# A change to a kernel

A Trainium2 kernel in Tile. Each change is traced through the code before it is run; then its result is given, and at the end why.

## The reference

~~~python
import math
import jax, jax.numpy as jnp
from jax import lax
import numpy as np
D_MODEL = 1024
BATCH = 1
SEQ = 256
DEPTH = 2
N_MIXERS = 2
N_SSD_LAYERS = (DEPTH + 1) // 2
N_SC_LAYERS = DEPTH // 2
RMS_EPS = 1e-5
D_FF = 2816
SSD_EXPAND = 2
SSD_D_INNER = SSD_EXPAND * D_MODEL
SSD_HEAD_DIM = 64
SSD_N_HEADS = SSD_D_INNER // SSD_HEAD_DIM
SSD_N_GROUPS = 4
SSD_HEADS_PER_GROUP = SSD_N_HEADS // SSD_N_GROUPS
SSD_D_STATE = 128
SSD_CONV_W = 4
SSD_CHUNK = 128
SSD_CONV_DIM = SSD_D_INNER + 2 * SSD_N_GROUPS * SSD_D_STATE
SSD_IN_DIM = SSD_D_INNER + SSD_CONV_DIM + SSD_N_HEADS
SSD_DT_MIN = 1e-3
SSD_DT_MAX = 1e-1
SC_CONV_W = 3
kernel_name = "hybrid_ssd_shortconv_macaron"
def rmsnorm(x, w):
    xf = x.astype(jnp.float32)
    inv = lax.rsqrt(jnp.mean(xf * xf, axis=-1, keepdims=True) + RMS_EPS)
    return (xf * inv).astype(x.dtype) * w
def swiglu(h, w_gate, w_up, w_down):
    return (jax.nn.silu(h @ w_gate) * (h @ w_up)) @ w_down
def causal_dwconv(u, w):
    k_w = w.shape[0]
    s = u.shape[1]
    upad = jnp.pad(u, ((0, 0), (k_w - 1, 0), (0, 0)))
    out = upad[:, 0:s] * w[0]
    for k in range(1, k_w):
        out = out + upad[:, k:k + s] * w[k]
    return out
def causal_decay(a_cs):
    t = a_cs.shape[-1]
    seg = a_cs[..., :, None] - a_cs[..., None, :]
    mask = jnp.tril(jnp.ones((t, t), dtype=bool))
    return jnp.exp(jnp.where(mask, seg, -jnp.inf))
def ssd_chunked(x, dt, a, bm, cm):
    b, s = x.shape[0], x.shape[1]
    nc = s // SSD_CHUNK
    G, E, P, L = SSD_N_GROUPS, SSD_HEADS_PER_GROUP, SSD_HEAD_DIM, SSD_CHUNK
    x_dt = x.astype(jnp.float32) * dt[..., None]
    xc = x_dt.reshape(b, nc, L, G, E, P)
    ac = (dt * a).reshape(b, nc, L, G, E).transpose(0, 3, 4, 1, 2)
    bc = bm.astype(jnp.float32).reshape(b, nc, L, G, SSD_D_STATE)
    cc = cm.astype(jnp.float32).reshape(b, nc, L, G, SSD_D_STATE)
    a_cs = jnp.cumsum(ac, axis=-1)
    lmat = causal_decay(a_cs)
    cb = jnp.einsum("bclgn,bcsgn->bgcls", cc, bc)
    y_diag = jnp.einsum("bgcls,bgecls,bcsgep->bclgep", cb, lmat, xc)
    decay_states = jnp.exp(a_cs[..., -1:] - a_cs)
    states = jnp.einsum("bclgn,bgecl,bclgep->bcgepn", bc, decay_states, xc)
    states = jnp.concatenate([jnp.zeros_like(states[:, :1]), states], axis=1)
    chunk_tot = jnp.pad(a_cs[..., -1], ((0, 0), (0, 0), (0, 0), (1, 0)))
    decay_chunk = causal_decay(jnp.cumsum(chunk_tot, axis=-1))
    new_states = jnp.einsum("bgezc,bcgepn->bzgepn", decay_chunk, states)
    prev_states = new_states[:, :-1]
    y_off = jnp.einsum("bclgn,bcgepn,bgecl->bclgep", cc, prev_states, jnp.exp(a_cs))
    return (y_diag + y_off).reshape(b, s, SSD_N_HEADS, P)
def ssd_mixer(h, w_in, conv_w, conv_b, dt_bias, a_log, d_skip, norm_w, w_out):
    b, s, _ = h.shape
    zxbcdt = h @ w_in
    z = zxbcdt[..., :SSD_D_INNER]
    xbc = zxbcdt[..., SSD_D_INNER:SSD_D_INNER + SSD_CONV_DIM]
    dt_raw = zxbcdt[..., SSD_D_INNER + SSD_CONV_DIM:]
    xbc = jax.nn.silu(causal_dwconv(xbc, conv_w) + conv_b)
    gn = SSD_N_GROUPS * SSD_D_STATE
    xs = xbc[..., :SSD_D_INNER].reshape(b, s, SSD_N_HEADS, SSD_HEAD_DIM)
    bm = xbc[..., SSD_D_INNER:SSD_D_INNER + gn].reshape(b, s, SSD_N_GROUPS, SSD_D_STATE)
    cm = xbc[..., SSD_D_INNER + gn:].reshape(b, s, SSD_N_GROUPS, SSD_D_STATE)
    dt = jax.nn.softplus(dt_raw.astype(jnp.float32) + dt_bias.astype(jnp.float32))
    a = -jnp.exp(a_log.astype(jnp.float32))
    y = ssd_chunked(xs, dt, a, bm, cm)
    y = y + xs.astype(jnp.float32) * d_skip.astype(jnp.float32)[:, None]
    y = y.reshape(b, s, SSD_D_INNER)
    g = y * jax.nn.silu(z.astype(jnp.float32))
    gg = g.reshape(b, s, SSD_N_GROUPS, SSD_D_INNER // SSD_N_GROUPS)
    gg = gg * lax.rsqrt(jnp.mean(gg * gg, axis=-1, keepdims=True) + RMS_EPS)
    g = gg.reshape(b, s, SSD_D_INNER).astype(h.dtype) * norm_w
    return g @ w_out
def shortconv_mixer(h, w_in, conv_w, w_out):
    bcu = h @ w_in
    bg = bcu[..., :D_MODEL]
    cg = bcu[..., D_MODEL:2 * D_MODEL]
    u = bcu[..., 2 * D_MODEL:]
    v = causal_dwconv(cg * u, conv_w)
    return (bg * v) @ w_out
def setup_inputs(seed: int = 0) -> dict:
    key = jax.random.key(seed)
    ks = jax.random.split(key, 20)
    f32 = jnp.float32
    nrm = lambda k, shape, fan_in: jax.random.normal(k, shape, f32) * (fan_in ** -0.5)
    x = jax.random.normal(ks[0], (BATCH, SEQ, D_MODEL), f32)
    norm_w = 1.0 + 0.01 * jax.random.normal(ks[1], (DEPTH, 3, D_MODEL), f32)
    ffn_w_gate = nrm(ks[2], (DEPTH, 2, D_MODEL, D_FF), D_MODEL)
    ffn_w_up = nrm(ks[3], (DEPTH, 2, D_MODEL, D_FF), D_MODEL)
    ffn_w_down = nrm(ks[4], (DEPTH, 2, D_FF, D_MODEL), D_FF)
    ssd_w_in = nrm(ks[5], (N_SSD_LAYERS, D_MODEL, SSD_IN_DIM), D_MODEL)
    ssd_conv_w = nrm(ks[6], (N_SSD_LAYERS, SSD_CONV_W, SSD_CONV_DIM), SSD_CONV_W)
    ssd_conv_b = 0.01 * jax.random.normal(ks[7], (N_SSD_LAYERS, SSD_CONV_DIM), f32)
    dt0 = jnp.exp(jax.random.uniform(ks[8], (N_SSD_LAYERS, SSD_N_HEADS), f32)
                  * (math.log(SSD_DT_MAX) - math.log(SSD_DT_MIN)) + math.log(SSD_DT_MIN))
    ssd_dt_bias = dt0 + jnp.log(-jnp.expm1(-dt0))
    ssd_a_log = jnp.log(jax.random.uniform(ks[9], (N_SSD_LAYERS, SSD_N_HEADS), f32, 1.0, 16.0))
    ssd_d = 1.0 + 0.1 * jax.random.normal(ks[10], (N_SSD_LAYERS, SSD_N_HEADS), f32)
    ssd_norm_w = 1.0 + 0.01 * jax.random.normal(ks[11], (N_SSD_LAYERS, SSD_D_INNER), f32)
    ssd_w_out = nrm(ks[12], (N_SSD_LAYERS, SSD_D_INNER, D_MODEL), SSD_D_INNER)
    sc_w_in = nrm(ks[13], (N_SC_LAYERS, D_MODEL, 3 * D_MODEL), D_MODEL)
    sc_conv_w = nrm(ks[14], (N_SC_LAYERS, SC_CONV_W, D_MODEL), SC_CONV_W)
    sc_w_out = nrm(ks[15], (N_SC_LAYERS, D_MODEL, D_MODEL), D_MODEL)
    final_norm_w = 1.0 + 0.01 * jax.random.normal(ks[16], (D_MODEL,), f32)
    return {"x": x, "norm_w": norm_w, "ffn_w_gate": ffn_w_gate, "ffn_w_up": ffn_w_up,
            "ffn_w_down": ffn_w_down, "ssd_w_in": ssd_w_in, "ssd_conv_w": ssd_conv_w,
            "ssd_conv_b": ssd_conv_b, "ssd_dt_bias": ssd_dt_bias, "ssd_a_log": ssd_a_log,
            "ssd_d": ssd_d, "ssd_norm_w": ssd_norm_w, "ssd_w_out": ssd_w_out,
            "sc_w_in": sc_w_in, "sc_conv_w": sc_conv_w, "sc_w_out": sc_w_out,
            "final_norm_w": final_norm_w}
def reference(x, norm_w, ffn_w_gate, ffn_w_up, ffn_w_down, ssd_w_in, ssd_conv_w, ssd_conv_b,
              ssd_dt_bias, ssd_a_log, ssd_d, ssd_norm_w, ssd_w_out, sc_w_in, sc_conv_w,
              sc_w_out, final_norm_w):
    for i in range(DEPTH):
        x = x + 0.5 * swiglu(rmsnorm(x, norm_w[i, 0]), ffn_w_gate[i, 0], ffn_w_up[i, 0], ffn_w_down[i, 0])
        h = rmsnorm(x, norm_w[i, 1])
        j = i // N_MIXERS
        if i % N_MIXERS == 0:
            mix = ssd_mixer(h, ssd_w_in[j], ssd_conv_w[j], ssd_conv_b[j], ssd_dt_bias[j],
                            ssd_a_log[j], ssd_d[j], ssd_norm_w[j], ssd_w_out[j])
        else:
            mix = shortconv_mixer(h, sc_w_in[j], sc_conv_w[j], sc_w_out[j])
        x = x + mix
        x = x + 0.5 * swiglu(rmsnorm(x, norm_w[i, 2]), ffn_w_gate[i, 1], ffn_w_up[i, 1], ffn_w_down[i, 1])
    return rmsnorm(x, final_norm_w)
_drawn_inputs = setup_inputs
def setup_inputs(seed=0):
    import zlib
    import numpy as np
    out = dict(_drawn_inputs(seed))
    spreads = {}
    factors = {'norm_w': 2.96,
     'ssd_conv_b': 4.222,
     'ssd_norm_w': 21.238,
     'final_norm_w': 32.724,
     'ssd_d': 8.0}
    for name, (base, spread) in spreads.items():
        noise = np.random.default_rng([zlib.crc32(name.encode()), seed]).standard_normal(out[name].shape)
        drawn = base * np.exp(spread * noise) if base else spread * noise
        out[name] = __import__('jax').numpy.asarray(drawn.astype(out[name].dtype))
    for name, factor in factors.items():
        out[name] = (out[name] * factor).astype(out[name].dtype)
    return out
~~~

## The kernel

This version passes the check below.

~~~python
from contextlib import ExitStack
import numpy as np
import concourse.bacc as bacc
import concourse.bass as bass
import concourse.tile as tile
from concourse import mybir
from concourse._compat import with_exitstack
from concourse.bass_utils import run_bass_kernel_spmd
F32 = mybir.dt.float32
F32R = mybir.dt.float32r
AF = mybir.ActivationFunctionType
ALU = mybir.AluOpType
P = 128
T = 256
D = 1024
DFF = 2816
KD = D // P
KF = DFF // P
NH = 32
DI = 2048
EPS = 1e-5
UNIT = 8 * P
C_NORM = 0
C_FINAL = C_NORM + 48
C_SSDN = C_FINAL + 8
C_CW = C_SSDN + 16
C_CB = C_CW + 96
C_SCW = C_CB + 24
C_DSK = C_SCW + 24
C_DTB = C_DSK + 16
C_ALOG = C_DTB + 32
C_ALL = C_ALOG + 32
def tile_order():
    o = []
    def col(a, c, ks, w=P):
        o.extend((a, k * P, c, w) for k in ks)
    def heads(cols, nk, last):
        for a, c in cols:
            col(a, c, range(nk - last))
        for a, c in cols:
            col(a, c, range(nk - last, nk))
    def ffn(i, j):
        g, u, d = f"gate{i}{j}", f"up{i}{j}", f"down{i}{j}"
        heads([(g, 0), (u, 0)], KD, 1)
        for m in range(1, KF):
            col(g, m * P, range(KD))
            col(u, m * P, range(KD))
        heads([(d, 0), (d, P)], KF, 2)
        for m in range(2, KD):
            col(d, m * P, range(KF))
    ffn(0, 0)
    s = "ssd_in"
    b0, c0 = DI + DI, DI + DI + 512
    heads([(s, b0), (s, c0)], KD, 1)
    col(s, DI + 3072, range(KD), NH)
    for g in range(1, 4):
        col(s, b0 + g * P, range(KD))
        col(s, c0 + g * P, range(KD))
    for step in SSD_STEPS:
        kind, h = step[0], int(step[1])
        if kind in "xz":
            col(s, (DI if kind == "x" else 0) + (2 * h + int(step[2])) * P, range(KD))
        if kind == "o":
            for k, m in out_order(h, int(step[2])):
                col("ssd_out", m * P, [k])
    ffn(0, 1)
    ffn(1, 0)
    s = "sc_in"
    heads([(s, 0), (s, D), (s, 2 * D)], KD, 1)
    for m in range(1, KD):
        for b in range(3):
            col(s, b * D + m * P, range(KD))
    heads([("sc_out", 0), ("sc_out", P)], KD, 1)
    for m in range(2, KD):
        col("sc_out", m * P, range(KD))
    ffn(1, 1)
    return o
SSD_STEPS = (
    "x00 c0 x01 z00 e0 z01 z10 c1 z11 x10 t0 x11 z20 e1 u0 z21 "
    "x20 y0 x21 d2 t1 z30 e2 z31 u1 "
    "x30 y1 x31 t2 z40 e3 z41 u2 n0 "
    "x40 y2 x41 c2 d3 t3 z50 e4 z51 u3 o00 "
    "x50 y3 o01 x51 t4 o02 z60 e5 z61 u4 n1 o03 "
    "x60 y4 x61 c3 t5 z70 e6 z71 u5 o10 "
    "x70 y5 x71 o11 t6 e7 n2 o12 u6 o13 t7 y6 o20 u7 o21 y7 o22 n3 o23 o30 o31 o32 o33"
).split()
def out_order(g, q):
    ks = range(4 * g, 4 * g + 4)
    if g < 3:
        return [(ks[q], m) for m in range(KD)]
    return [(k, m) for k in ks for m in (2 * q, 2 * q + 1)]
def units():
    us, cur, w, cap = [], [], 0, 2 * P
    for t in tile_order():
        if w + t[3] > cap:
            us.append(cur)
            cur, w = [], 0
            cap = 2 * P if len(us) < 4 else UNIT
        cur.append(t)
        w += t[3]
    us.append(cur)
    return us
class Weights:
    LOOK = 2
    RAW = 5
    def __init__(self, nc, pool, flat, us):
        self.nc, self.pool, self.flat, self.us = nc, pool, flat, us
        self.raw, self.parts = {}, {}
        self.loaded = self.split_to = self.cur = self.idx = 0
        self.off = 0
    def load(self):
        u = self.loaded
        w = sum(t[3] for t in self.us[u])
        r = self.pool.tile([P, UNIT], F32, tag="raw", name=f"raw{u}", bufs=self.RAW)
        src = self.flat[self.off : self.off + P * w].rearrange("(p c) -> p c", p=P)
        self.nc.sync.dma_start(r[:, :w], src)
        self.off += P * w
        self.raw[u] = (r, w)
        self.loaded += 1
    def split(self):
        u = self.split_to
        while self.loaded <= min(u + self.RAW - 1, len(self.us) - 1):
            self.load()
        r, w = self.raw.pop(u)
        hi = self.pool.tile([P, UNIT], F32R, tag="whi", name=f"whi{u}", bufs=self.LOOK + 2)
        lo = self.pool.tile([P, UNIT], F32R, tag="wlo", name=f"wlo{u}", bufs=self.LOOK + 2)
        self.nc.scalar.copy(hi[:, :w], r[:, :w])
        self.nc.vector.tensor_sub(lo[:, :w], r[:, :w], hi[:, :w].bitcast(F32))
        self.parts[u] = (hi, lo)
        self.split_to += 1
    def next(self, a, r0, c0):
        if self.idx == len(self.us[self.cur]):
            self.parts.pop(self.cur)
            self.cur += 1
            self.idx = 0
        while self.split_to <= min(self.cur + self.LOOK, len(self.us) - 1):
            self.split()
        u = self.us[self.cur]
        t = u[self.idx]
        assert t[:3] == (a, r0, c0), (t, a, r0, c0)
        o = sum(x[3] for x in u[: self.idx])
        self.idx += 1
        hi, lo = self.parts[self.cur]
        return hi[:, o : o + t[3]], lo[:, o : o + t[3]]
@with_exitstack
def trunk(ctx: ExitStack, tc: tile.TileContext, xT, flat, par, cst, out):
    nc = tc.nc
    vec, act, pe = nc.vector, nc.scalar, nc.tensor
    const = ctx.enter_context(tc.tile_pool(name="const", bufs=1))
    wp = ctx.enter_context(tc.tile_pool(name="wp", bufs=2))
    big = ctx.enter_context(tc.tile_pool(name="big", bufs=1))
    tmp = ctx.enter_context(tc.tile_pool(name="tmp", bufs=2))
    psum = ctx.enter_context(tc.tile_pool(name="psum", bufs=1, space=bass.MemoryType.PSUM))
    dram = ctx.enter_context(tc.tile_pool(name="dram", bufs=1, space=bass.MemoryType.DRAM))
    W = Weights(nc, wp, flat, units())
    x = const.tile([P, KD, T], F32, tag="x", name="x")
    pr = const.tile([P, C_ALL], F32, tag="pr", name="pr")
    cs = const.tile([P, 3, P], F32, tag="cs", name="cs")
    nc.scalar.dma_start(x[:, 0:4], xT[:, 0:4])
    nc.scalar.dma_start(pr, par)
    nc.scalar.dma_start(x[:, 4:8], xT[:, 4:8])
    nc.scalar.dma_start(cs, cst)
    ident, tri, tris = cs[:, 0], cs[:, 1], cs[:, 2]
    meanD = const.tile([P, P], F32, tag="meanD", name="meanD")
    vec.memset(meanD, 1.0 / D)
    meanG = const.tile([P, P], F32, tag="meanG", name="meanG")
    vec.memset(meanG, 1.0 / 512)
    epst = const.tile([P, 1], F32, tag="eps", name="eps")
    vec.memset(epst, EPS)
    def c(i):
        return pr[:, i : i + 1]
    n = [0]
    def nm(s):
        n[0] += 1
        return f"{s}_{n[0]}"
    def pair():
        return psum.tile([P, 2, 512], F32, tag="pp", name=nm("pp"), bufs=2)
    def single():
        return psum.tile([P, 512], F32, tag="ps", name=nm("ps"), bufs=4)
    def sb(tag, shape, bufs=2, dt=F32):
        return tmp.tile(shape, dt, tag=tag, name=nm(tag), bufs=bufs)
    def mm(ps, a, k, col, xs, first, last):
        hi, lo = W.next(a, k * P, col)
        if last:
            pe.matmul(ps[:, :T], lo, xs[:, 0], start=False, stop=False)
        pe.matmul(ps, hi, xs.rearrange("p a t -> p (a t)"), start=first, stop=last)
        if not last:
            pe.matmul(ps[:, :T], lo, xs[:, 0], start=False, stop=False)
    def mm3(ps, a, k, col, xs, first, last):
        hi, lo = W.next(a, k * P, col)
        pe.matmul(ps, hi, xs[:, 0], start=first, stop=False)
        pe.matmul(ps, hi, xs[:, 1], start=False, stop=False)
        pe.matmul(ps, lo, xs[:, 0], start=False, stop=last)
    def run(f, tgts, nk, xs, last=0):
        for lo_k, hi_k in ((0, nk - last), (nk - last, nk)):
            for ps, a, col in tgts:
                for k in range(lo_k, hi_k):
                    f(ps, a, k, col, xs[k], k == 0, k == nk - 1)
    def hilo(dst, src):
        act.copy(dst[:, 0], src)
        vec.tensor_sub(dst[:, 1], src, dst[:, 0].bitcast(F32))
    st = {}
    def feed(m, widx):
        xm = x[:, m]
        if widx is not None:
            w = c(C_NORM + widx * 8 + m)
            t = big.tile([P, 2, T], F32R, tag="xhl", name=nm("xhl"), bufs=KD)
            act.activation(t[:, 0], xm, AF.Copy, scale=w)
            vec.scalar_tensor_tensor(
                t[:, 1], xm, w, t[:, 0].bitcast(F32), op0=ALU.mult, op1=ALU.subtract
            )
            st.setdefault("xhl", []).append(t)
        if m == 0:
            s = st["sq"] = sb("sqs", [P, T], 2)
            act.activation(s, xm, AF.Square)
        else:
            q = sb("sq", [P, T], 2)
            act.activation(q, xm, AF.Square)
            vec.tensor_add(st["sq"], st["sq"], q)
    def rms_inv(mean, sq):
        ps = single()
        pe.matmul(ps[:, :T], mean, sq, start=True, stop=True)
        r = sb("rt", [P, T], 1)
        act.activation(r, ps[:, :T], AF.Sqrt, bias=epst)
        v = sb("inv", [P, T], 2)
        vec.reciprocal(v, r)
        return v
    def residual(m, ps, scale, widx):
        xm = x[:, m]
        t = sb("u4", [P, T], 2)
        vec.scalar_tensor_tensor(t, ps[:, T:], scale, xm, op0=ALU.mult, op1=ALU.add)
        vec.scalar_tensor_tensor(xm, ps[:, :T], scale, t, op0=ALU.mult, op1=ALU.add)
        feed(m, widx)
    def both(a):
        return a.unsqueeze(1).broadcast_to([P, 2, T])
    def ffn(i, j, nxt):
        xs = st.pop("xhl")
        sq = st.pop("sq")
        g, u, d = f"gate{i}{j}", f"up{i}{j}", f"down{i}{j}"
        acts = []
        inv = None
        for m in range(KF):
            pp = pair()
            run(mm, [(pp[:, 0], g, m * P), (pp[:, 1], u, m * P)], KD, xs, 1 if m == 0 else 0)
            if m == 0:
                inv = rms_inv(meanD, sq)
            pb = sb("t2a", [P, 2, T], 2)
            act.copy(pb, pp[:, :, T:])
            s = sb("t2b", [P, 2, T], 3)
            vec.tensor_add(s, pp[:, :, :T], pb)
            vec.tensor_mul(s, s, both(inv))
            sg = sb("u3", [P, T], 2)
            act.activation(sg, s[:, 0], AF.Silu)
            vec.tensor_mul(sg, sg, s[:, 1])
            t = big.tile([P, 2, T], F32R, tag="blk", name=nm("ac"), bufs=KF)
            hilo(t, sg)
            acts.append(t)
        project(d, KF, acts, 2, 0.5, nxt)
    def project(a, nk, ins, last, scale, nxt, head=2):
        ps = [single() for _ in range(head)]
        run(mm, [(ps[m], a, m * P) for m in range(head)], nk, ins, last)
        for m in range(head):
            residual(m, ps[m], scale, nxt)
        for m in range(head, KD):
            p1 = single()
            run(mm, [(p1, a, m * P)], nk, ins)
            residual(m, p1, scale, nxt)
    def ssd(nxt):
        xs = st.pop("xhl")
        sq = st.pop("sq")
        ea = sb("ea", [P, NH], 1)
        act.activation(ea, pr[:, C_ALOG : C_ALOG + NH], AF.Exp)
        cw = sb("cw", [P, 120], 1)
        vec.tensor_scalar_mul(cw, pr[:, C_CW : C_CW + 120], 0.5)
        def conv_silu(dst, u, ct):
            a = sb("u2", [P, T], 3)
            def w(k):
                return cw[:, ct * 4 + k : ct * 4 + k + 1]
            act.activation(a, u, AF.Identity, bias=cw[:, 96 + ct : 97 + ct], scale=w(3))
            for sh in (1, 2, 3):
                vec.scalar_tensor_tensor(
                    a[:, sh:], u[:, : T - sh], w(3 - sh), a[:, sh:], op0=ALU.mult, op1=ALU.add
                )
            th = sb("u3", [P, T], 2)
            act.activation(th, a, AF.Tanh)
            vec.scalar_tensor_tensor(dst, th, 1.0, a, op0=ALU.add, op1=ALU.mult)
        b0, c0 = 2 * DI, 2 * DI + 512
        bT = [sb(f"bT{g}", [P, T], 1) for g in range(4)]
        cT = [sb(f"cT{g}", [P, T], 1) for g in range(4)]
        cbm = [sb(f"cbm{g}", [P, 2, P], 1) for g in range(4)]
        bk = [sb(f"bk{g}", [P, P], 1) for g in range(4)]
        raw = [None] * 4
        def bc(g):
            pp = pair()
            run(
                mm3,
                [(pp[:, 0, :T], "ssd_in", b0 + g * P), (pp[:, 1, :T], "ssd_in", c0 + g * P)],
                KD, xs, 1 if g == 0 else 0,
            )
            return pp
        def bc_norm(g, pp):
            raw[g] = sb("bc", [P, 2, T], 3)
            vec.tensor_mul(raw[g], pp[:, :, :T], both(inv))
        def bc_conv(g):
            conv_silu(bT[g], raw[g][:, 0], 16 + g)
            conv_silu(cT[g], raw[g][:, 1], 20 + g)
        def renorm(m):
            f = sb("u1", [P, T], 3)
            vec.tensor_mul(f, x[:, m], inv)
            w = c(C_NORM + 8 + m)
            t = big.tile([P, 2, T], F32R, tag="blk", name=nm("xn"), bufs=KF)
            act.activation(t[:, 0], f, AF.Copy, scale=w)
            vec.scalar_tensor_tensor(
                t[:, 1], f, w, t[:, 0].bitcast(F32), op0=ALU.mult, op1=ALU.subtract
            )
            return t
        def dt_path():
            pt = single()
            for b in range(2):
                pe.transpose(pt[:, b * NH : (b + 1) * NH], db[:NH, b * P : (b + 1) * P], ident[:NH, :NH])
            v, e, s, z, q, dt = (sb(f"dt{k}", [P, 2, NH], 1) for k in range(6))
            vec.tensor_add(
                v,
                pt[:, : 2 * NH].rearrange("p (b h) -> p b h", b=2),
                pr[:, C_DTB : C_DTB + NH].unsqueeze(1).broadcast_to([P, 2, NH]),
            )
            vec.scalar_tensor_tensor(e, v, -1.0, v, op0=ALU.mult, op1=ALU.max)
            act.activation(e, e, AF.Exp, scale=-1.0)
            vec.tensor_scalar_add(s, e, 2.0)
            vec.reciprocal(s, s)
            vec.tensor_mul(s, e, s)
            vec.tensor_mul(z, s, s)
            vec.tensor_scalar_mul(q, z, 1.0 / 15)
            for k in (13, 11, 9, 7, 5, 3):
                vec.scalar_tensor_tensor(q, q, 1.0 / k, z, op0=ALU.add, op1=ALU.mult)
            vec.scalar_tensor_tensor(q, q, 1.0, s, op0=ALU.add, op1=ALU.mult)
            vec.tensor_scalar_max(v, v, 0.0)
            vec.scalar_tensor_tensor(dt, q, 2.0, v, op0=ALU.mult, op1=ALU.add)
            ac = sb("ac", [P, 2, NH], 1)
            vec.scalar_tensor_tensor(
                ac, dt, -1.0, ea.unsqueeze(1).broadcast_to([P, 2, NH]), op0=ALU.mult, op1=ALU.mult
            )
            return dt, ac
        def decay_path(dt, ac):
            pa = single()
            pe.matmul(pa[:, : 2 * NH], tri, ac.rearrange("p b h -> p (b h)"), start=True, stop=True)
            pe.matmul(pa[:, 2 * NH : 3 * NH], tris, ac[:, 0], start=True, stop=True)
            pc = single()
            for b in range(2):
                pe.matmul(pc[:NH, b * P : (b + 1) * P], ac[:, b], tri, start=True, stop=True)
            at = sb("at", [P, T], 1)
            act.copy(at[:NH], pc[:NH, :T])
            ad = dram.tile([NH, T], F32, tag="ad", name="ad")
            nc.scalar.dma_start(ad, at[:NH])
            acs = sb("acs", [P, 2, NH], 1)
            vec.tensor_copy(acs, pa[:, : 2 * NH].rearrange("p (b h) -> p b h", b=2))
            dd = sb("dd", [P, NH], 1)
            act.activation(dd, pa[:, 2 * NH : 3 * NH], AF.Exp)
            vec.tensor_mul(dd, dd, dt[:, 0])
            return acs, dd, ad
        def cb_path(g):
            pcb = single()
            for ch in range(2):
                sl = slice(ch * P, (ch + 1) * P)
                pe.matmul(pcb[:, sl], bT[g][:, sl], cT[g][:, sl], start=True, stop=True)
            pe.transpose(pcb[:, T : T + P], bT[g][:, :P], ident)
            vec.tensor_mul(
                cbm[g],
                pcb[:, :T].rearrange("p (b t) -> p b t", b=2),
                tri.unsqueeze(1).broadcast_to([P, 2, P]),
            )
            act.copy(bk[g], pcb[:, T : T + P])
        pp = bc(0)
        inv = rms_inv(meanD, sq)
        pdt = single()
        run(mm, [(pdt[:NH], "ssd_in", DI + 3072)], KD, xs)
        db = sb("db", [P, T], 1)
        act.copy(db[:NH], pdt[:NH, T:])
        vec.tensor_add(db[:NH], pdt[:NH, :T], db[:NH])
        vec.tensor_mul(db[:NH], db[:NH], inv[:NH])
        bc_norm(0, pp)
        pp = bc(1)
        xn = [renorm(m) for m in range(4)]
        bc_norm(1, pp)
        with tc.high_priority(offset=400):
            dt, ac = dt_path()
        pp = bc(2)
        xn += [renorm(m) for m in range(4, 8)]
        with tc.high_priority(offset=400):
            acs, dd, ad = decay_path(dt, ac)
        bc_norm(2, pp)
        bc_conv(0)
        pp = bc(3)
        bc_conv(1)
        bc_norm(3, pp)
        xh, zh, gp = {}, {}, {}
        xdt, xdec, mt, ce, acb, state = {}, {}, {}, {}, {}, {}
        outs = [None] * 16
        def bcast(h):
            a = acb[h] = sb("acb", [P, 4, T], 2)
            nc.scalar.dma_start(a, ad[4 * h : 4 * h + 4].partition_broadcast(P))
        def do_x(h, e):
            if e == 0:
                xh[h] = big.tile([P, 2, T], F32, tag="blk", name=nm("xs"), bufs=KF)
            ps = single()
            run(mm3, [(ps[:, :T], "ssd_in", DI + (2 * h + e) * P)], KD, xn)
            conv_silu(xh[h][:, e], ps[:, :T], 2 * h + e)
        def do_z(h, e):
            if e == 0:
                zh[h] = big.tile([P, 2, T], F32, tag="blk", name=nm("zs"), bufs=KF)
            ps = single()
            run(mm3, [(ps[:, :T], "ssd_in", (2 * h + e) * P)], KD, xn)
            th = sb("u3", [P, T], 2)
            act.activation(th, ps[:, :T], AF.Tanh, scale=0.5)
            vec.scalar_tensor_tensor(zh[h][:, e], th, 1.0, ps[:, :T], op0=ALU.add, op1=ALU.mult)
        def do_t(h):
            pt = single()
            for ch in range(2):
                for e in range(2):
                    pe.transpose(
                        pt[:, ch * T + e * P : ch * T + (e + 1) * P],
                        xh[h][:, e, ch * P : (ch + 1) * P],
                        ident,
                    )
            ptv = pt.rearrange("p (c h q) -> p c h q", c=2, h=4)
            hs = slice(4 * h, 4 * h + 4)
            a = xdt[h] = sb("t2a", [P, 2, 4, 64], 2)
            for ch in range(2):
                for q in range(4):
                    act.activation(
                        a[:, ch, q], ptv[:, ch, q], AF.Copy, scale=dt[:, ch, 4 * h + q : 4 * h + q + 1]
                    )
            b = xdec[h] = sb("xdec", [P, 4, 64], 2)
            vec.tensor_mul(b, ptv[:, 0], dd[:, hs].unsqueeze(2).broadcast_to([P, 4, 64]))
        def do_e(h):
            g = h // 2
            a = acb[h]
            e = mt[h] = sb("mt", [P, 4, T], 2)
            for q in range(4):
                for ch in range(2):
                    sl = slice(ch * P, (ch + 1) * P)
                    hd = 4 * h + q
                    vec.tensor_scalar(
                        e[:, q, sl], a[:, q, sl], acs[:, ch, hd : hd + 1], 0.0,
                        op0=ALU.subtract, op1=ALU.min,
                    )
            act.activation(e, e, AF.Exp)
            vec.tensor_mul(
                e, e, cbm[g].rearrange("p b t -> p (b t)").unsqueeze(1).broadcast_to([P, 4, T])
            )
            f = ce[h] = sb("t2b", [P, 4, P], 3)
            act.activation(f, a[:, :, P:], AF.Exp)
            vec.tensor_mul(f, f, cT[g][:, P:].unsqueeze(1).broadcast_to([P, 4, P]))
            if h + 2 < 8:
                bcast(h + 2)
        def do_u(h):
            ps = single()
            pe.matmul(
                ps[:, :T], bk[h // 2], xdec[h].rearrange("p h q -> p (h q)"), start=True, stop=True
            )
            s = state[h] = sb("state", [P, T], 2)
            act.copy(s, ps[:, :T])
        def do_y(h):
            g = h // 2
            s = state[h]
            py = single()
            for ch in range(2):
                for e in range(2):
                    for b in range(2):
                        hd = 2 * e + b
                        o = py[64 * b : 64 * b + 64, e * T + ch * P : e * T + (ch + 1) * P]
                        pe.matmul(
                            o, xdt[h][:, ch, hd], mt[h][:, hd, ch * P : (ch + 1) * P],
                            start=True, stop=ch == 0,
                        )
                        if ch == 1:
                            pe.matmul(
                                o, s[:, hd * 64 : (hd + 1) * 64], ce[h][:, hd], start=False, stop=True
                            )
            for e in range(2):
                m = 2 * h + e
                y = sb("u4", [P, T], 2)
                vec.scalar_tensor_tensor(
                    y, xh[h][:, e], c(C_DSK + m), py[:, e * T : (e + 1) * T], op0=ALU.mult, op1=ALU.add
                )
                z = zh[h][:, e]
                vec.scalar_tensor_tensor(z, y, 0.5, z, op0=ALU.mult, op1=ALU.mult)
                if m % 4 == 0:
                    gp[g] = sb("gsq", [P, T], 2)
                    act.activation(gp[g], z, AF.Square)
                else:
                    q = sb("sq", [P, T], 2)
                    act.activation(q, z, AF.Square)
                    nc.gpsimd.tensor_add(gp[g], gp[g], q)
        def group_norm(g):
            iv = rms_inv(meanG, gp[g])
            for m in range(4 * g, 4 * g + 4):
                z = zh[m // 2][:, m % 2]
                f = sb("u4", [P, T], 2)
                vec.scalar_tensor_tensor(f, z, c(C_SSDN + m), iv, op0=ALU.mult, op1=ALU.mult)
                if g < 2:
                    t = big.tile([P, 2, T], F32R, tag="xhl", name=nm("gn"), bufs=KD)
                else:
                    t = big.tile([P, 2, T], F32R, tag="blk", name=nm("gn"), bufs=KF)
                outs[m] = t
                hilo(t, f)
        acc = []
        def do_o(g, q):
            if not acc:
                acc.extend([pair(), pair()])
            for k, m in out_order(g, q):
                hi, lo = W.next("ssd_out", k * P, m * P)
                o = acc[m // 4][:, m % 4 // 2, m % 2 * T : (m % 2 + 1) * T]
                xk = outs[k]
                pe.matmul(o, hi, xk[:, 0], start=k == 0 and m % 2 == 0, stop=False)
                pe.matmul(o, hi, xk[:, 1], start=False, stop=False)
                pe.matmul(o, lo, xk[:, 0], start=False, stop=k == 15 and m % 2 == 1)
                if k == 15 and m % 2 == 1:
                    for mm_ in (m - 1, m):
                        xm = x[:, mm_]
                        o = acc[m // 4][:, m % 4 // 2, mm_ % 2 * T : (mm_ % 2 + 1) * T]
                        vec.tensor_add(xm, o, xm)
                        feed(mm_, nxt)
        bcast(0)
        bcast(1)
        todo = {
            "x": do_x, "z": do_z, "t": do_t, "e": do_e, "u": do_u, "y": do_y, "n": group_norm,
            "c": cb_path, "d": bc_conv, "o": do_o,
        }
        for step in SSD_STEPS:
            todo[step[0]](*map(int, step[1:]))
    def shortconv(nxt):
        xs = st.pop("xhl")
        sq = st.pop("sq")
        outs = []
        inv = inv2 = None
        for m in range(KD):
            ps = [single() for _ in range(3)]
            run(mm3, [(ps[b][:, :T], "sc_in", b * D + m * P) for b in range(3)], KD, xs, 1 if m == 0 else 0)
            if m == 0:
                inv = rms_inv(meanD, sq)
                inv2 = sb("inv2", [P, T], 1)
                vec.tensor_mul(inv2, inv, inv)
            q = sb("u1", [P, T], 3)
            act.copy(q, ps[1][:, :T])
            vec.tensor_mul(q, ps[2][:, :T], q)
            vec.tensor_mul(q, q, inv2)
            v = sb("u2", [P, T], 3)
            def w(k):
                return c(C_SCW + m * 3 + k)
            act.activation(v, q, AF.Copy, scale=w(2))
            for sh in (1, 2):
                vec.scalar_tensor_tensor(
                    v[:, sh:], q[:, : T - sh], w(2 - sh), v[:, sh:], op0=ALU.mult, op1=ALU.add
                )
            vec.tensor_mul(v, ps[0][:, :T], v)
            vec.tensor_mul(v, v, inv)
            t = big.tile([P, 2, T], F32R, tag="blk", name=nm("sv"), bufs=KF)
            hilo(t, v)
            outs.append(t)
        project("sc_out", KD, outs, 1, 1.0, nxt)
    for m in range(KD):
        feed(m, 0)
    ffn(0, 0, 1)
    ssd(2)
    ffn(0, 1, 3)
    ffn(1, 0, 4)
    shortconv(5)
    ffn(1, 1, None)
    inv = rms_inv(meanD, st.pop("sq"))
    for m in range(KD):
        o = sb("u5", [P, T], 2)
        vec.scalar_tensor_tensor(o, x[:, m], c(C_FINAL + m), inv, op0=ALU.mult, op1=ALU.mult)
        nc.sync.dma_start(out[m * P : (m + 1) * P], o)
def per_channel(a):
    a = np.asarray(a, np.float32)
    t = a.shape[-1] // P
    return a.reshape(-1, t, P).transpose(2, 0, 1)
def kernel(**inputs):
    z = {k: np.asarray(v) for k, v in inputs.items()}
    src = {"ssd_in": z["ssd_w_in"][0], "ssd_out": z["ssd_w_out"][0],
           "sc_in": z["sc_w_in"][0], "sc_out": z["sc_w_out"][0]}
    for i in range(2):
        for j in range(2):
            src[f"gate{i}{j}"] = z["ffn_w_gate"][i, j]
            src[f"up{i}{j}"] = z["ffn_w_up"][i, j]
            src[f"down{i}{j}"] = z["ffn_w_down"][i, j]
    us = units()
    flat = np.empty(sum(P * t[3] for u in us for t in u), np.float32)
    o = 0
    for u in us:
        w = sum(t[3] for t in u)
        blk = flat[o : o + P * w].reshape(P, w)
        cc = 0
        for a, r0, c0, wd in u:
            blk[:, cc : cc + wd] = src[a][r0 : r0 + P, c0 : c0 + wd]
            cc += wd
        o += P * w
    xT = np.ascontiguousarray(z["x"][0].reshape(T, KD, P).transpose(2, 1, 0))
    par = np.concatenate(
        [
            per_channel(z["norm_w"]).reshape(P, 48),
            per_channel(z["final_norm_w"]).reshape(P, 8),
            per_channel(z["ssd_norm_w"]).reshape(P, 16),
            per_channel(z["ssd_conv_w"]).transpose(0, 2, 1).reshape(P, 96),
            per_channel(z["ssd_conv_b"]).reshape(P, 24),
            per_channel(z["sc_conv_w"]).transpose(0, 2, 1).reshape(P, 24),
            per_channel(np.repeat(z["ssd_d"][0], 64)).reshape(P, 16),
            np.broadcast_to(z["ssd_dt_bias"], (P, NH)),
            np.broadcast_to(z["ssd_a_log"], (P, NH)),
        ],
        axis=1,
    )
    par = np.ascontiguousarray(par)
    i = np.arange(P)
    cst = np.stack(
        [i[:, None] == i[None], i[:, None] <= i[None], i[:, None] > i[None]], axis=1
    ).astype(np.float32)
    arrays = {"xT": xT, "flat": flat, "par": par, "cst": cst}
    nc = bacc.Bacc("TRN2", target_bir_lowering=False, num_devices=1)
    args = [
        nc.dram_tensor(k, a.shape, mybir.dt.from_np(a.dtype), kind="ExternalInput").ap()
        for k, a in arrays.items()
    ]
    out = nc.dram_tensor("out", (D, T), F32, kind="ExternalOutput").ap()
    with tile.TileContext(nc) as tc:
        trunk(tc, *args, out)
    r = run_bass_kernel_spmd(nc, [arrays], core_ids=[0])
    return np.ascontiguousarray(np.asarray(r.results[0]["out"]).T).reshape(1, T, D)
~~~

## The check

Each version is built for the chip and then run in the instruction-level simulator with its race detector on. The run must end, and the outputs must be finite and agree with the reference within bounds. A version can fail by a data race, a semaphore race, a deadlock, NaN or inf, wrong values, a read of memory that it has not written, or a refusal by the build. The simulator fills memory that was never written with NaN and refuses most reads of bytes that still belong to an earlier tile. Tile gives a tile its slot at its first write; tiles of one tag take their slots in the order in which the code first writes them, while other ready work may be reordered; a deadlock over slots is found when the kernel is built. The race detector takes semaphore waits and drains, with what follows from them, as order. Queue order serves between TensorE's matmuls and transposes, except in the row-tile case below; on another engine it does not order a compute instruction's write after an earlier compute instruction's read, whatever the distance. It also counts as data races, when nothing orders them, two engines on one PSUM bank and 32-partition quadrant, reads included; two matmuls from different row tiles of one tiling mode into one bank and quadrant; and two Pool instructions in which different Q7 cores both read or both write the same 16 partitions, the cores being counted from each operand's start partition. A wait on an engine's compute instruction covers its earlier compute instructions. Most reads of SBUF or PSUM bytes last written under another tensor's name are refused, padding included.

## Change 1, to the kernel above

~~~diff
--- before.py
+++ after.py
@@ -76,14 +76,14 @@
     ffn(1, 1)
     return o
 SSD_STEPS = (
-    "x00 c0 x01 z00 e0 z01 z10 c1 z11 x10 t0 x11 z20 e1 u0 z21 "
-    "x20 y0 x21 d2 t1 z30 e2 z31 u1 "
-    "x30 y1 x31 t2 z40 e3 z41 u2 n0 "
-    "x40 y2 x41 c2 d3 t3 z50 e4 z51 u3 o00 "
-    "x50 y3 o01 x51 t4 o02 z60 e5 z61 u4 n1 o03 "
-    "x60 y4 x61 c3 t5 z70 e6 z71 u5 o10 "
-    "x70 y5 x71 o11 t6 e7 n2 o12 u6 o13 t7 y6 o20 u7 o21 y7 o22 n3 o23 o30 o31 o32 o33"
+    "d0 d1 x00 x01 z00 x10 x11 c0 z01 d2 x20 x21 t0 c1 x30 x31 z10 d3 x40 x41 t1 z11 x50 x51 c2 "
+    "x60 x61 c3 x70 x71 "
+    "e0 e1 z20 u0 z21 y0 t2 z30 e2 u1 z31 y1 t3 z40 e3 u2 n0 z41 y2 t4 z50 e4 u3 z51 y3 t5 o00 "
+    "e5 o01 u4 n1 z60 y4 t6 o02 e6 z61 u5 o03 y5 t7 z70 e7 o10 u6 n2 z71 o11 y6 o12 u7 o13 o20 "
+    "y7 o21 o22 n3 o23 o30 o31 o32 o33"
 ).split()
+SILU_TILES = 4
+RELU_HEADS = 2
 def out_order(g, q):
     ks = range(4 * g, 4 * g + 4)
     if g < 3:
@@ -163,8 +163,10 @@
     ident, tri, tris = cs[:, 0], cs[:, 1], cs[:, 2]
     meanD = const.tile([P, P], F32, tag="meanD", name="meanD")
     vec.memset(meanD, 1.0 / D)
-    meanG = const.tile([P, P], F32, tag="meanG", name="meanG")
-    vec.memset(meanG, 1.0 / 512)
+    ones = const.tile([P, 2], F32, tag="ones", name="ones")
+    vec.memset(ones, 1.0)
+    mhalf = const.tile([P, 2], F32, tag="mhalf", name="mhalf")
+    vec.memset(mhalf, -0.5)
     epst = const.tile([P, 1], F32, tag="eps", name="eps")
     vec.memset(epst, EPS)
     def c(i):
@@ -225,6 +227,22 @@
         v = sb("inv", [P, T], 2)
         vec.reciprocal(v, r)
         return v
+    def tok_inv(scale, sq):
+        ps = single()
+        for b in range(2):
+            pe.matmul(
+                ps[:, 2 * b : 2 * b + 2], sq[:, b * P : (b + 1) * P], ones, start=True, stop=True
+            )
+        v = sb("tv", [P, 2], 2)
+        act.activation(v, ps[:, 0:4:2], AF.Identity, bias=epst, scale=scale)
+        nc.gpsimd.tensor_tensor(v, v, mhalf, op=ALU.pow)
+        q = single()
+        for b in range(2):
+            pe.matmul(
+                q[:, b * P : (b + 1) * P], v[:, b : b + 1].broadcast_to([P, P]), ident,
+                start=True, stop=True,
+            )
+        return q[:, :T]
     def residual(m, ps, scale, widx):
         xm = x[:, m]
         t = sb("u4", [P, T], 2)
@@ -270,20 +288,16 @@
         sq = st.pop("sq")
         ea = sb("ea", [P, NH], 1)
         act.activation(ea, pr[:, C_ALOG : C_ALOG + NH], AF.Exp)
-        cw = sb("cw", [P, 120], 1)
-        vec.tensor_scalar_mul(cw, pr[:, C_CW : C_CW + 120], 0.5)
         def conv_silu(dst, u, ct):
             a = sb("u2", [P, T], 3)
             def w(k):
-                return cw[:, ct * 4 + k : ct * 4 + k + 1]
-            act.activation(a, u, AF.Identity, bias=cw[:, 96 + ct : 97 + ct], scale=w(3))
+                return c(C_CW + ct * 4 + k)
+            act.activation(a, u, AF.Identity, bias=c(C_CB + ct), scale=w(3))
             for sh in (1, 2, 3):
                 vec.scalar_tensor_tensor(
                     a[:, sh:], u[:, : T - sh], w(3 - sh), a[:, sh:], op0=ALU.mult, op1=ALU.add
                 )
-            th = sb("u3", [P, T], 2)
-            act.activation(th, a, AF.Tanh)
-            vec.scalar_tensor_tensor(dst, th, 1.0, a, op0=ALU.add, op1=ALU.mult)
+            act.activation(dst, a, AF.Silu)
         b0, c0 = 2 * DI, 2 * DI + 512
         bT = [sb(f"bT{g}", [P, T], 1) for g in range(4)]
         cT = [sb(f"cT{g}", [P, T], 1) for g in range(4)]
@@ -371,7 +385,8 @@
             )
             act.copy(bk[g], pcb[:, T : T + P])
         pp = bc(0)
-        inv = rms_inv(meanD, sq)
+        inv = sb("inv", [P, T], 2)
+        act.copy(inv, tok_inv(1.0 / D, sq))
         pdt = single()
         run(mm, [(pdt[:NH], "ssd_in", DI + 3072)], KD, xs)
         db = sb("db", [P, T], 1)
@@ -389,9 +404,7 @@
         with tc.high_priority(offset=400):
             acs, dd, ad = decay_path(dt, ac)
         bc_norm(2, pp)
-        bc_conv(0)
         pp = bc(3)
-        bc_conv(1)
         bc_norm(3, pp)
         xh, zh, gp = {}, {}, {}
         xdt, xdec, mt, ce, acb, state = {}, {}, {}, {}, {}, {}
@@ -410,9 +423,13 @@
                 zh[h] = big.tile([P, 2, T], F32, tag="blk", name=nm("zs"), bufs=KF)
             ps = single()
             run(mm3, [(ps[:, :T], "ssd_in", (2 * h + e) * P)], KD, xn)
-            th = sb("u3", [P, T], 2)
-            act.activation(th, ps[:, :T], AF.Tanh, scale=0.5)
-            vec.scalar_tensor_tensor(zh[h][:, e], th, 1.0, ps[:, :T], op0=ALU.add, op1=ALU.mult)
+            z = zh[h][:, e]
+            if 2 * h + e < SILU_TILES:
+                act.activation(z, ps[:, :T], AF.Silu)
+            else:
+                th = sb("u3", [P, T], 2)
+                act.activation(th, ps[:, :T], AF.Tanh, scale=0.5)
+                vec.scalar_tensor_tensor(z, th, 1.0, ps[:, :T], op0=ALU.add, op1=ALU.mult)
         def do_t(h):
             pt = single()
             for ch in range(2):
@@ -423,7 +440,6 @@
                         ident,
                     )
             ptv = pt.rearrange("p (c h q) -> p c h q", c=2, h=4)
-            hs = slice(4 * h, 4 * h + 4)
             a = xdt[h] = sb("t2a", [P, 2, 4, 64], 2)
             for ch in range(2):
                 for q in range(4):
@@ -431,7 +447,10 @@
                         a[:, ch, q], ptv[:, ch, q], AF.Copy, scale=dt[:, ch, 4 * h + q : 4 * h + q + 1]
                     )
             b = xdec[h] = sb("xdec", [P, 4, 64], 2)
-            vec.tensor_mul(b, ptv[:, 0], dd[:, hs].unsqueeze(2).broadcast_to([P, 4, 64]))
+            for q in range(4):
+                act.activation(
+                    b[:, q], ptv[:, 0, q], AF.Copy, scale=dd[:, 4 * h + q : 4 * h + q + 1]
+                )
         def do_e(h):
             g = h // 2
             a = acb[h]
@@ -440,11 +459,17 @@
                 for ch in range(2):
                     sl = slice(ch * P, (ch + 1) * P)
                     hd = 4 * h + q
-                    vec.tensor_scalar(
-                        e[:, q, sl], a[:, q, sl], acs[:, ch, hd : hd + 1], 0.0,
-                        op0=ALU.subtract, op1=ALU.min,
-                    )
-            act.activation(e, e, AF.Exp)
+                    if q < RELU_HEADS:
+                        act.activation(
+                            e[:, q, sl], a[:, q, sl], AF.Relu, bias=acs[:, ch, hd : hd + 1], scale=-1.0
+                        )
+                    else:
+                        vec.tensor_scalar(
+                            e[:, q, sl], a[:, q, sl], acs[:, ch, hd : hd + 1], 0.0,
+                            op0=ALU.subtract, op1=ALU.min,
+                        )
+            act.activation(e[:, :RELU_HEADS], e[:, :RELU_HEADS], AF.Exp, scale=-1.0)
+            act.activation(e[:, RELU_HEADS:], e[:, RELU_HEADS:], AF.Exp)
             vec.tensor_mul(
                 e, e, cbm[g].rearrange("p b t -> p (b t)").unsqueeze(1).broadcast_to([P, 4, T])
             )
@@ -484,7 +509,10 @@
                     y, xh[h][:, e], c(C_DSK + m), py[:, e * T : (e + 1) * T], op0=ALU.mult, op1=ALU.add
                 )
                 z = zh[h][:, e]
-                vec.scalar_tensor_tensor(z, y, 0.5, z, op0=ALU.mult, op1=ALU.mult)
+                if m < SILU_TILES:
+                    vec.tensor_mul(z, y, z)
+                else:
+                    vec.scalar_tensor_tensor(z, y, 0.5, z, op0=ALU.mult, op1=ALU.mult)
                 if m % 4 == 0:
                     gp[g] = sb("gsq", [P, T], 2)
                     act.activation(gp[g], z, AF.Square)
@@ -493,7 +521,7 @@
                     act.activation(q, z, AF.Square)
                     nc.gpsimd.tensor_add(gp[g], gp[g], q)
         def group_norm(g):
-            iv = rms_inv(meanG, gp[g])
+            iv = tok_inv(1.0 / 512, gp[g])
             for m in range(4 * g, 4 * g + 4):
                 z = zh[m // 2][:, m % 2]
                 f = sb("u4", [P, T], 2)
~~~

### Trace

1. The hunks, in order.
- `SSD_STEPS` is reordered: all x steps come early, and `d0 d1` join the list. `SILU_TILES = 4` and `RELU_HEADS = 2` are new.
- Constants: `meanG` goes; `ones` and `mhalf`, each [P,2], arrive.
- `tok_inv`: two tiles of tag `ps`, one of new tag `tv`, and a Pool `pow`.
- `conv_silu`: `cw` and Tanh go, Silu comes; the convolution reads `c(C_CW..)` and `c(C_CB..)`.
- `inv` now comes from `tok_inv`, through `act.copy`.
- `bc_conv(0)` and `bc_conv(1)` leave their places before and after `pp = bc(3)`.
- `do_z`: Silu for tiles 0 to 3. `do_y`: a plain multiply for them.
- `do_t`: `xdec` by four ScalarE copies.
- `do_e`: heads 0 and 1 by Relu, then Exp with scale -1.
- `group_norm`: `iv` is now a PSUM slice.

2. Step list against producers. x00 to x71 and z00 to z71 each occur sixteen times; c and d occur four times; t, e, u, y occur eight times. `n0` follows y1, `n1` follows y3, `n2` follows y5, `n3` follows y7. The o steps run o00 to o33 in order, and o00, o10, o20, o30 follow n0 to n3. Before y0 stand t0, e0, u0, z00, z01; before y4 stand t4, e4, u4, z40, z41; before y7 stand t7, e7, u7, z70, z71. Each c step follows its d step: d0..c0, d1..c1, d2..c2, d3..c3. `do_e(0)` follows c0, `do_e(6)` follows c3.

3. Does the weight stream still match? `tile_order` walks the same `SSD_STEPS` and emits for `x`, `z` and `o` only; the host packs `flat` from `units()`. The assert in `W.next` sees the same order on both sides. Closed.

4. Tags with two slots. `xdt` (`t2a`): t0, t1, then t2 after y0; t6 after y4; t7 after y5. `xdec`: t2 after u0, t6 after u4, t7 after u5. `mt`: e0, e1, then e2 after y0, e5 after y3, e7 after y5. `ce` (`t2b`) has three slots. `state`: u1 follows y0, and u7 follows y6. `acb`: `bcast(h + 2)` comes after the readers of `acb[h]`. `gsq`: g=1 starts at y2, after n0. None needs a slot whose reader is later in the code.

5. Tag `blk`, 22 slots. Live after x71: 8 `xn`, 8 `xh`, `zh[0]`, `zh[1]`, which is 18. z20 makes 19. y0 frees `xh[0]`, then z30 gives 19. By z60, xh0 to xh3 are free and n0, n1 have freed zh0 to zh3. At n2 the live tiles are 8 xn, xh6, xh7, zh4 to zh7: 14, plus 4 outputs is 18. n3 comes after z71, so `xn` is gone. Slots come from a free pool, so no shortage appears.

6. Tag `bc`, three slots, four tiles. `bc_norm(3)` now stands before `bc_conv(0)`, which is step `d0`. `raw[3]` must wait for the slot of `raw[0]`, whose last readers are the two `conv_silu` calls of d0. Is that a cycle? d0 reads `raw[0]`, `c(..)`, and writes tag `u2`, `bT0` and `cT0`. None of these comes from `bc_norm(3)`: `u2` is first used by d0 itself in this layer, and `bT0`, `cT0` have own tags. `raw[3]` takes its slot at its first write, and ready work of other tags may go ahead, so d0's VectorE work can be placed before that multiply. While waiting, `bc_norm(3)` holds one pair of two; the next pair users are the o steps. The x steps use `ps` and `u2`, and `u2` is first written d0, d1, x00 in order, none behind `raw[3]`. `raw[3]` is read only by d3. No cycle is found, provided that the scheduler passes over the blocked multiply; this is the tightest slot order of the change.

7. `tok_inv`, arithmetic. The first matmul has stationary `sq[:, b*P:(b+1)*P]`, moving `ones` [128,2], giving sums per token on partitions, in columns 2b and 2b+1. `ps[:, 0:4:2]` picks columns 0 and 2, both written. The second `start=True` in the bank clears bits and not data, as the Trainium skill's PSUM page states, and nothing accumulates, so column 0 survives. The activation gives sum·scale + eps; `pow` with -0.5 gives the inverse root of a positive number.
The second pair: the stationary has `v[k]` in all 128 columns, moving `ident`, so out[m,n] = v[n]. That is the per-token factor on all partitions. `ones` and `mhalf` are written by `vec.memset` before. Correct.

8. Legality there. Pool's operands `v` and `mhalf` are SBUF. In-place on [P,2], both inputs and the output start at partition 0, so each core touches its own 16 partitions. Whether Pool accepts `pow` the Trainium skill does not say; no printed line forbids it. The stationary's zero column step stays within one row. ScalarE reads PSUM fp32, aligned.

9. `iv` in PSUM: `scalar_tensor_tensor(f, z, c(C_SSDN + m), iv, ...)` has `z` in SBUF and only `iv` in PSUM. The Trainium skill's PSUM page allows at most one PSUM tensor input, and the pointer scalar is not counted. `q` stays live for four multiplies; these need `u4` and, through `hilo`, slots of `xhl` or `blk`. `xhl`: the old `xs` tiles were last read by bc(3) and the dt run, before n0. `blk` by step 5. The first `ps` tile of `tok_inv` is released after one activation, so at most one of four slots is held. No cycle.
Different engines meet on this bank only as PE write then VectorE read, a data dependency Tile orders.

10. `conv_silu` values: the old form halved weights and bias, then (tanh+1)·a. The new form takes full weights and Silu. `C_CB = C_CW + 96` matches the old column 96+ct. Same function.

11. `do_z` and `do_y`: for m = 0..3, Silu then `y*z`; for m = 4..15, twice silu with 0.5 in `do_y`. The conditions `2*h+e < 4` and `m < 4` with m = 2h+e agree at 3 and 4.

12. `do_e`: Relu(-a + acs) = max(acs - a, 0); Exp with scale -1 gives exp(min(a - acs, 0)), as in the other heads. Masked entries have exponent 0, so they stay finite before the mask. The two Exps cover e[:, 0:2] and e[:, 2:4], all four heads, all written. `acs[:, ch, hd:hd+1]` is a [P,1] pointer.

13. `do_t`: `ptv[:, 0, q]` times `dd[:, 4h+q]` equals the removed broadcast multiply; all four 64-wide blocks are written. `dt` and `dd` exist before t0.

14. Activation function sets: Silu, Tanh, Exp, Relu, Identity and Copy are loaded by the compiler's pass. Space shrinks: `cw` (480 bytes) and `meanG` (512 bytes) go, a few small tiles come.

15. Weighing. No value error, unwritten read or unordered access was found. The riskiest new access is `raw[3]`'s first write ahead of d0; it closes because d0 depends on nothing behind that write. Next is the Pool `pow`, on legal memory. The forecast is a pass, with a build-time slot deadlock or a refusal of `pow` as the remaining risks.

Verdict before the run: it passes the check (chance of passing: 80 in 100).

### Result

The version passed the check.

## Why change 1 passed

A near version produced NaN or inf:

~~~text
NonfiniteError: dt.float32@mt_288_3208_set:[[1024, 128], [1, 512]]_acted has 1022 nonfinite elements, 1.5594482421875%
~~~

From that version to this one:

~~~diff
--- before.py
+++ after.py
@@ -460,8 +460,13 @@
                     sl = slice(ch * P, (ch + 1) * P)
                     hd = 4 * h + q
-                    vec.tensor_scalar(
-                        e[:, q, sl], a[:, q, sl], acs[:, ch, hd : hd + 1], 0.0,
-                        op0=ALU.subtract, op1=ALU.min,
-                    )
+                    if q < RELU_HEADS:
+                        act.activation(
+                            e[:, q, sl], a[:, q, sl], AF.Relu, bias=acs[:, ch, hd : hd + 1], scale=-1.0
+                        )
+                    else:
+                        vec.tensor_scalar(
+                            e[:, q, sl], a[:, q, sl], acs[:, ch, hd : hd + 1], 0.0,
+                            op0=ALU.subtract, op1=ALU.min,
+                        )
             act.activation(e[:, :RELU_HEADS], e[:, :RELU_HEADS], AF.Exp, scale=-1.0)
             act.activation(e[:, RELU_HEADS:], e[:, RELU_HEADS:], AF.Exp)
~~~

The place that could most easily have broken is `do_e`, where the two exponentials now carry different signs. `act.activation(e[:, :RELU_HEADS], e[:, :RELU_HEADS], AF.Exp, scale=-1.0)` negates its input, so heads 0 and 1 must hold a nonnegative value.

The line that supplies it is `AF.Relu, bias=acs[:, ch, hd : hd + 1], scale=-1.0`. By the Trainium skill's "ScalarE: Activation LUTs", an activation computes `func(scale * in + bias)`, so this gives max(acs - a, 0). The Exp then yields exp(min(a - acs, 0)), at most 1.

The near version filled all four heads with `op0=ALU.subtract, op1=ALU.min`, a value at or below 0, and still negated it for the first two. Those heads became exp(max(acs - a, 0)), which grows without bound where the decay is strong and overflows fp32.

The message fits: it names an `mt` tile after an activation (`_acted`), over 512 elements on 128 partitions. That is two heads of 256, the half written with `scale=-1.0`. Its 1022 nonfinite elements of 65536 are the printed 1.559%.

The deciding rule is the sign agreement in the code, with the activation formula from the skill page.

The trace in hindsight. The forecast was right. Step 12 decided it: it derived `exp(min(a - acs, 0))` for the Relu heads and matched it to the others, which is the property that the near version lacks. 

Step 6 rested on a proviso about the builder, "provided that the scheduler passes over the blocked multiply"; the build raised no deadlock, which settles that doubt for this version. Step 8 left open whether Pool takes `pow`; the build and the simulator accepted it, while a run on the chip is not run. Step 14 left the table loads to the compiler.

To carry over. When part of a tile moves to a form with the opposite sign ahead of a shared exponential, check for each slice that the clamp's sign and the exponential's `scale` together keep the argument at or below 0.
